# Moving the low-half subtractions of Q, V and the output weights in the attention loop from VectorE to GpSimd

A Trainium2 kernel in raw Bass, reviewed for correctness before it was run.

## The reference

~~~python
import jax, jax.numpy as jnp
from jax import lax
import numpy as np
D_MODEL = 1024
BATCH = 1
SEQ = 1024
DEPTH = 2
N_A_LAYERS = DEPTH // 2
N_B_LAYERS = DEPTH - N_A_LAYERS
CHUNK = 128
SGU_WIDTH = D_MODEL
SGU_GROUPS = 8
SGU_GROUP_DIM = SGU_WIDTH // SGU_GROUPS
HEAD_DIM = 64
N_Q_HEADS = D_MODEL // HEAD_DIM
N_KV_HEADS = 4
Q_PER_KV = N_Q_HEADS // N_KV_HEADS
WINDOW = 128
BLOCK = WINDOW
D_FF = ((8 * D_MODEL // 3 + 255) // 256) * 256
CONV_WIDTH = 3
EPS = 1e-6
kernel_name = "yoco_gmlp_swa_sink_convffn"
def rms_norm(x, g):
    xf = x.astype(jnp.float32)
    y = xf * lax.rsqrt(jnp.mean(xf * xf, axis=-1, keepdims=True) + EPS)
    return (y * g.astype(jnp.float32)).astype(x.dtype)
def alibi_slopes(n_heads):
    h = jnp.arange(1, n_heads + 1, dtype=jnp.float32)
    return jnp.exp2(-8.0 * h / n_heads)
def causal_depthwise_conv(h, w, b):
    c = h.shape[-1]
    y = lax.conv_general_dilated(
        h, w[:, None, :].astype(h.dtype), window_strides=(1,),
        padding=[(CONV_WIDTH - 1, 0)], dimension_numbers=("NWC", "WIO", "NWC"),
        feature_group_count=c)
    return y + b.astype(h.dtype)
def conv_ffn(x, g_norm, w_in, conv_w, conv_b, w_out):
    h = rms_norm(x, g_norm)
    hu = causal_depthwise_conv(h @ w_in, conv_w, conv_b)
    gate, up = jnp.split(hu, 2, axis=-1)
    return (jax.nn.silu(gate) * up) @ w_out
def chunked_sgu(x, g_norm, w_in, g_v, w_s, b_s, w_out):
    b, s, _ = x.shape
    nc = s // CHUNK
    h = rms_norm(x, g_norm)
    z = jax.nn.gelu(h @ w_in, approximate=False)
    u, v = jnp.split(z, 2, axis=-1)
    v = rms_norm(v, g_v).reshape(b, nc, CHUNK, SGU_GROUPS, SGU_GROUP_DIM)
    tril = jnp.tril(jnp.ones((CHUNK, CHUNK), dtype=bool))
    w_causal = jnp.where(tril[None], w_s, 0).astype(v.dtype)
    sv = jnp.einsum("gts,bnsgc->bntgc", w_causal, v) + b_s.T.astype(v.dtype)[None, None, :, :, None]
    y = u.reshape(b, nc, CHUNK, SGU_GROUPS, SGU_GROUP_DIM) * sv
    return y.reshape(b, s, SGU_WIDTH) @ w_out
def to_band(t):
    b, s, hk, hd = t.shape
    blk = t.reshape(b, s // BLOCK, BLOCK, hk, hd)
    prev = jnp.pad(blk[:, :-1], ((0, 0), (1, 0), (0, 0), (0, 0), (0, 0)))
    return jnp.concatenate([prev, blk], axis=2)
def shared_kv(x, g_kv, w_kv, g_k):
    b, s, _ = x.shape
    kv = rms_norm(x, g_kv) @ w_kv
    k, v = jnp.split(kv, 2, axis=-1)
    k = rms_norm(k.reshape(b, s, N_KV_HEADS, HEAD_DIM), g_k)
    v = v.reshape(b, s, N_KV_HEADS, HEAD_DIM)
    return to_band(k), to_band(v)
def swa_sink_attention(x, k_band, v_band, g_norm, w_q, g_q, sinks, w_o):
    b, s, _ = x.shape
    nb = s // BLOCK
    q = (rms_norm(x, g_norm) @ w_q).reshape(b, s, N_Q_HEADS, HEAD_DIM)
    q = rms_norm(q, g_q).reshape(b, nb, BLOCK, N_KV_HEADS, Q_PER_KV, HEAD_DIM)
    logits = jnp.einsum("bntkgd,bnskd->bnkgts", q, k_band).astype(jnp.float32)
    logits = logits * (HEAD_DIM ** -0.5)
    t_idx = jnp.arange(BLOCK)[:, None]
    j_idx = jnp.arange(2 * BLOCK)[None, :]
    dist = t_idx + BLOCK - j_idx
    in_window = (dist >= 0) & (dist < WINDOW)
    first_blk = (jnp.arange(nb) == 0)[:, None, None] & (j_idx < BLOCK)[None]
    mask = in_window[None] & ~first_blk
    slopes = alibi_slopes(N_Q_HEADS).reshape(N_KV_HEADS, Q_PER_KV)
    bias = -slopes[:, :, None, None] * dist.astype(jnp.float32)[None, None]
    logits = jnp.where(mask[None, :, None, None], logits + bias[None, None], -jnp.inf)
    sink = sinks.astype(jnp.float32).reshape(N_KV_HEADS, Q_PER_KV)[None, None, :, :, None, None]
    m = jnp.maximum(jnp.max(logits, axis=-1, keepdims=True), sink)
    p = jnp.exp(logits - m)
    denom = jnp.sum(p, axis=-1, keepdims=True) + jnp.exp(sink - m)
    p = (p / denom).astype(v_band.dtype)
    o = jnp.einsum("bnkgts,bnskd->bntkgd", p, v_band).reshape(b, s, N_Q_HEADS * HEAD_DIM)
    return o @ w_o
def setup_inputs(seed: int = 0) -> dict:
    key = jax.random.key(seed)
    ks = jax.random.split(key, 20)
    def nrm(k, shape, scale):
        return jax.random.normal(k, shape, jnp.float32) * scale
    def gain(k, shape):
        return 1.0 + 0.1 * jax.random.normal(k, shape, jnp.float32)
    qd = N_Q_HEADS * HEAD_DIM
    return {
        "x": nrm(ks[0], (BATCH, SEQ, D_MODEL), 1.0),
        "a_norm": gain(ks[1], (N_A_LAYERS, D_MODEL)),
        "a_w_in": nrm(ks[2], (N_A_LAYERS, D_MODEL, 2 * SGU_WIDTH), D_MODEL ** -0.5),
        "a_v_norm": gain(ks[3], (N_A_LAYERS, SGU_WIDTH)),
        "a_w_s": nrm(ks[4], (N_A_LAYERS, SGU_GROUPS, CHUNK, CHUNK), CHUNK ** -0.5),
        "a_b_s": gain(ks[5], (N_A_LAYERS, SGU_GROUPS, CHUNK)),
        "a_w_out": nrm(ks[6], (N_A_LAYERS, SGU_WIDTH, D_MODEL), SGU_WIDTH ** -0.5),
        "f_norm": gain(ks[7], (DEPTH, D_MODEL)),
        "f_w_in": nrm(ks[8], (DEPTH, D_MODEL, 2 * D_FF), D_MODEL ** -0.5),
        "f_conv_w": nrm(ks[9], (DEPTH, CONV_WIDTH, 2 * D_FF), CONV_WIDTH ** -0.5),
        "f_conv_b": nrm(ks[10], (DEPTH, 2 * D_FF), 0.02),
        "f_w_out": nrm(ks[11], (DEPTH, D_FF, D_MODEL), D_FF ** -0.5),
        "kv_norm": gain(ks[12], (D_MODEL,)),
        "w_kv": nrm(ks[13], (D_MODEL, 2 * N_KV_HEADS * HEAD_DIM), D_MODEL ** -0.5),
        "k_norm": gain(ks[14], (HEAD_DIM,)),
        "b_norm": gain(ks[15], (N_B_LAYERS, D_MODEL)),
        "b_w_q": nrm(ks[16], (N_B_LAYERS, D_MODEL, qd), D_MODEL ** -0.5),
        "b_q_norm": gain(ks[17], (N_B_LAYERS, HEAD_DIM)),
        "b_sinks": nrm(ks[18], (N_B_LAYERS, N_Q_HEADS), 1.0),
        "b_w_o": nrm(ks[19], (N_B_LAYERS, qd, D_MODEL), qd ** -0.5),
    }
def reference(x, a_norm, a_w_in, a_v_norm, a_w_s, a_b_s, a_w_out,
              f_norm, f_w_in, f_conv_w, f_conv_b, f_w_out,
              kv_norm, w_kv, k_norm,
              b_norm, b_w_q, b_q_norm, b_sinks, b_w_o):
    k_band = None
    v_band = None
    for layer in range(DEPTH):
        if layer < N_A_LAYERS:
            i = layer
            x = x + chunked_sgu(x, a_norm[i], a_w_in[i], a_v_norm[i], a_w_s[i], a_b_s[i], a_w_out[i])
        else:
            j = layer - N_A_LAYERS
            x = x + swa_sink_attention(x, k_band, v_band, b_norm[j], b_w_q[j], b_q_norm[j],
                                       b_sinks[j], b_w_o[j])
        x = x + conv_ffn(x, f_norm[layer], f_w_in[layer], f_conv_w[layer], f_conv_b[layer],
                         f_w_out[layer])
        if layer == N_A_LAYERS - 1:
            k_band, v_band = shared_kv(x, kv_norm, w_kv, k_norm)
    return x
_drawn_inputs = setup_inputs
def setup_inputs(seed=0):
    import zlib
    import numpy as np
    out = dict(_drawn_inputs(seed))
    spreads = {}
    factors = {'f_conv_b': 3.245, 'k_norm': 3.597, 'b_norm': 3.514, 'b_q_norm': 3.514, 'b_sinks': 8.0}
    for name, (base, spread) in spreads.items():
        noise = np.random.default_rng([zlib.crc32(name.encode()), seed]).standard_normal(out[name].shape)
        drawn = base * np.exp(spread * noise) if base else spread * noise
        out[name] = __import__('jax').numpy.asarray(drawn.astype(out[name].dtype))
    for name, factor in factors.items():
        out[name] = (out[name] * factor).astype(out[name].dtype)
    return out
~~~

## The kernel before

This version passed the check below.

Parts that the change does not touch are left out, as marked.

~~~python
from contextlib import ExitStack
import concourse.bass as bass
from concourse import mybir
P = 128
D = 1024
T = 1024
KT = D // P
NCH = T // P
HALF = T // 2
HD = 64
NKV = 4
QPK = 4
FF = 2816
FT = FF // P
PAIRS = FT // 2
HB = 1024
RING = 3
EPS = 1e-6
MASKED = 1e30
ALU = mybir.AluOpType
ACT = mybir.ActivationFunctionType
F32 = mybir.dt.float32
F32R = mybir.dt.float32r
AX_X = mybir.AxisListType.X
COL_A_NORM = 0
COL_F_NORM = COL_A_NORM + KT
COL_KV_NORM = COL_F_NORM + 2 * KT
COL_B_NORM = COL_KV_NORM + KT
COL_A_V = COL_B_NORM + KT
COL_QG = COL_A_V + KT
COL_KG = COL_QG + 1
COL_SINK = COL_KG + 1
COL_CONV = COL_SINK + 16
N_PARAM = COL_CONV + 2 * 4 * 2 * FT
FFN_SLOTS = (0, 2, 1)
R_BANK = (3, 6)
LOADS_BEFORE_KV = 3 * KT // 2 + 2 * FT // 2
ADDED = (0, 14, 30, 44)
OUTS_A = 2 * KT
OUTS_F = OUTS_A + PAIRS * 2 * KT
COLS_ALL = (D + 2 * NKV * HD + D) // 512
TILES_A = KT // 2
BANKS_B = [OUTS_F // 4 + NKV * KT] * 2 + [OUTS_F // 4] * 2
BANKS_ALL = [n + PAIRS * KT // 2 for n in BANKS_B]
# ... lines 45 to 47 left out
class Count:
    def __init__(self, start=0):
        self.start, self.n, self.i, self.stride, self.first = start, 0, None, 0, 0
    def add(self, k=1):
        self.n += k
        return self.now()
    def now(self, off=0):
        v = self.start + self.n + off
        return v if self.i is None else self.i * self.stride + v
    def some(self):
        return self.i is not None or self.start + self.n > 0
    def enter(self, i, stride, first=0):
        self.start, self.n = self.start + self.n - first * stride, 0
        self.i, self.stride, self.first = i, stride, first
    def leave(self, trips):
        assert self.n == self.stride, (self.n, self.stride)
        self.start += self.stride * (trips + self.first)
        self.n, self.i = 0, None
def build(nc, x_t, w_av, w_au, w_ao, w_f_in, w_f_out, w_kv, w_q, w_o, w_s, b_s, params, out_t):
    ctx = ExitStack()
    with ctx:
        def sem(name):
            return ctx.enter_context(nc.semaphore(name))
        def sb(name, shape, dt, where=None):
            return (where or ctx).enter_context(nc.sbuf_tensor(name, shape, dt))
# ... lines 73 to 128 left out
        banks = ctx.enter_context(nc.psum_tensor("banks", [P, 8, HALF], F32))
        def flat(b0, n):
            return banks[:, b0:b0 + n, :].rearrange("p b t -> p (b t)")
        def twice(ap):
            return ap.unsqueeze(2).broadcast_to([P, ap.shape[1], 2, HD])
        w_landed = [sem(f"w_landed{s}") for s in range(RING)]
# ... lines 135 to 212 left out
        def _(sp):
            use = [Count() for _ in range(RING)]
            def load(slot, src):
                n = use[slot]
                if n.some():
                    sp.wait_ge(w_ready[slot], n.now())
                sp.dma_start(w_raw[:, slot, :], src).then_inc(w_landed[slot], 16)
                n.add()
            sp.dma_start(par[:, :], params).then_inc(par_landed, 16)
# ... lines 222 to 268 left out
            for half in range(2):
                tok = slice(half * HALF, (half + 1) * HALF)
                for dt in range(KT):
                    o = half * KT + dt
                    sp.wait_ge(out_free[o % 4], BANKS_ALL[o % 4] - 3 + o // 4)
                    sp.dma_start(out_t[dt * P:(dt + 1) * P, tok], xT[:, dt, tok]).then_inc(out_stored, 16)
            sp.wait_ge(out_stored, 16 * 2 * KT)
        @block.gpsimd
        def _(pool):
            nc.gpsimd.memset(ones[:, :], 1.0).then_inc(ones_done, 1)
            nc.gpsimd.memset(ident[:, :], 0.0).then_inc(consts_done, 1)
            pool.wait_ge(consts_done, 1)
            nc.gpsimd.affine_select(out=ident[:, :], in_=ident[:, :], compare_op=ALU.not_equal, fill=1.0,
                                    base=0, pattern=[[-1, P]], channel_multiplier=1).then_inc(consts_done, 1)
            for s in range(2):
                pool.sem_inc(cols_free[s], 1)
            pool.wait_ge(ws_landed, 16)
            w_in = ug[:, 0, :].rearrange("p (g t) -> p g t", g=8)
            nc.gpsimd.affine_select(out=w_in, in_=w_in, compare_op=ALU.is_ge, fill=0.0, base=0,
                                    pattern=[[0, 8], [1, P]], channel_multiplier=-1).then_inc(consts_done, 1)
            hh = Count()
            def h_odd(h_hi, h_lo):
                for half in range(2):
                    tok = slice(half * HALF, (half + 1) * HALF)
                    for k in range(1, KT, 2):
                        pool.wait_ge(h_hi_done, hh.add(2))
                        nc.gpsimd.tensor_tensor(h_lo[:, k, tok], h_f[:, 1, :], h_hi[:, k, tok].bitcast(F32),
                                                ALU.subtract).then_inc(h_ready[1], 1)
            h_odd(h_hi_a, h_lo_a)
            h_odd(h_hi_f, h_lo_f)
            use = [Count(LOADS_BEFORE_KV), Count(LOADS_BEFORE_KV)]
            def gains(col):
                for s in range(2):
                    w = w_raw[:, s, :].rearrange("p (k c) -> p k c", k=4)
                    pool.wait_ge(w_landed[s], use[s].add() * 16)
                    nc.gpsimd.tensor_tensor(w, w, par[:, col + 4 * s:col + 4 * s + 4].unsqueeze(2)
                                            .broadcast_to([P, 4, 256]), ALU.mult).then_inc(w_scaled[s], 1)
            gains(COL_KV_NORM)
            h_odd(h_hi_b, h_lo_b)
            gains(COL_KV_NORM)
            with pool.Fori(0, 4) as i:
                for c in use:
                    c.enter(i, 1)
                gains(COL_B_NORM)
                for c in use:
                    c.leave(4)
            for s in range(2):
                pool.wait_ge(w_landed[s], use[s].add() * 16)
                pool.sem_inc(w_scaled[s], 1)
            pool.wait_ge(cols_free[0], 1 + COLS_ALL)
            pool.wait_ge(cols_free[1], 1 + COLS_ALL)
            nc.gpsimd.iota(dist[:, :, :], pattern=[[-P, 2], [-1, P]], base=P, channel_multiplier=1,
                           allow_small_or_imprecise_dtypes=True).then_inc(consts_done, 1)
            pool.wait_ge(consts_done, 4)
            nc.gpsimd.affine_select(out=dist[:, 0, :], in_=dist[:, 0, :], compare_op=ALU.is_gt, fill=MASKED,
                                    base=0, pattern=[[1, P]], channel_multiplier=-1).then_inc(consts_done, 1)
            nc.gpsimd.affine_select(out=dist[:, 1, :], in_=dist[:, 1, :], compare_op=ALU.is_ge, fill=MASKED,
                                    base=0, pattern=[[-1, P]], channel_multiplier=1).then_inc(consts_done, 1)
            for h in range(NKV * QPK):
                last = nc.gpsimd.memset(slopes[:, h:h + 1], -(2.0 ** (-8.0 * (h + 1) / (NKV * QPK))))
            last.then_inc(consts_done, 1)
            blk = Count()
            def probabilities(n):
                b0 = 1 if n == 0 else 0
                pool.wait_ge(den_done, blk.add())
                p = lg[:, n % 2, :, b0:2, :].rearrange("p h b s -> p h (b s)")
                nc.gpsimd.tensor_tensor(p, p, small[:, 4 + n % 2, 16:20].unsqueeze(2)
                                        .broadcast_to([P, QPK, P * (2 - b0)]), ALU.mult).then_inc(p_done, 1)
            with pool.Fori(0, NKV) as j:
                blk.enter(j, NCH)
                for n in range(NCH):
                    probabilities(n)
                blk.leave(NKV)
            h_odd(h_hi_f, h_lo_f)
        @block.scalar
        def _(act):
            use = [Count() for _ in range(RING)]
            def split(slot, landed=w_landed, by=16):
                act.wait_ge(landed[slot], use[slot].add() * by)
                nc.scalar.activation(w_hi[:, slot, :], w_raw[:, slot, :], ACT.Copy).then_inc(w_hi_done[slot], 1)
            def split_scaled(slot):
                act.wait_ge(w_scaled[slot], use[slot].add() - LOADS_BEFORE_KV)
                nc.scalar.activation(w_hi[:, slot, :], w_raw[:, slot, :], ACT.Copy).then_inc(w_hi_done[slot], 1)
            def square(norm, half, k):
                j = 7 * half + k - 1
                if k and j >= 2:
                    act.wait_ge(sq_added, ADDED[norm] + j - 1)
                nc.scalar.activation(sqs[:, j % 2, :] if k else acc[:, half, :],
                                     xT[:, k, half * HALF:(half + 1) * HALF], ACT.Square).then_inc(sq_done, 1)
            def root(norm, half):
                c = slice(4 * half, 4 * half + 4)
                act.wait_ge(rec_done, 2 * norm + half + 1)
                nc.scalar.activation(small[:, 2, c], small[:, 3, c], ACT.Sqrt).then_inc(root_done, 1)
            def h_upper(norm, half, k, h_hi):
                act.wait_ge(h_f32, 16 * norm + 8 * half + k + 1)
                nc.scalar.activation(h_hi[:, k, half * HALF:(half + 1) * HALF], h_f[:, k % 2, :],
                                     ACT.Copy).then_inc(h_hi_done, 1)
            def norm_halves(norm, h_hi, ready, mid, late):
                for k in range(KT):
                    ready(0, k)
                    square(norm, 0, k)
                mid()
                root(norm, 0)
                for k in range(3):
                    ready(1, k)
                    square(norm, 1, k)
                for k in range(KT):
                    h_upper(norm, 0, k, h_hi)
                    if k + 3 < KT:
                        ready(1, k + 3)
                        square(norm, 1, k + 3)
                root(norm, 1)
                late()
                for k in range(KT):
                    h_upper(norm, 1, k, h_hi)
            def loop(first, trips, counts, body):
                with act.Fori(first, first + trips) as i:
                    for c, st in counts:
                        c.enter(i, st, first)
                    body(i)
                    for c, st in counts:
                        c.leave(trips)
            def x_ready(half, k):
                if k == 0:
# ... lines 393 to 404 left out
            def v_body(i):
                for s in range(2):
                    split_pair(s, split)
                    cb = i * 2 + s
                    nc.scalar.activation(v_sb[:, :, bass.ds(cb * 256, 256)],
                                         flat(4 * s, 4).rearrange("p (n c) -> p n c", c=256),
                                         ACT.Gelu).then_inc(cols_free[s], 1)
            loop(0, 2, [(use[0], 2), (use[1], 2), (cols[0], 1), (cols[1], 1), (halves, 2)], v_body)
            act.wait_ge(vr_rec, 1)
            nc.scalar.activation(small[:, 2, 0:NCH], small[:, 3, 0:NCH], ACT.Sqrt).then_inc(vr_root, 1)
# ... lines 415 to 426 left out
            def mixed(g):
                act.wait_ge(mix_full, g_n.add())
                nc.scalar.activation(nrm[:, 1, :].rearrange("p (n t) -> p n t", t=P),
                                     flat(4, 4).rearrange("p (n t) -> p n t", t=2 * P)[:, :, P:2 * P],
                                     ACT.Copy, scale=par[:, bass.ds(g + COL_A_V, 1)]).then_inc(mix_gain, 1)
            vn_upper(1)
            gate(0, None)
# ... lines 434 to 442 left out
            def y_upper(g):
                act.wait_ge(y_done, g + 1)
                nc.scalar.activation(h_hi_a[:, bass.ds(g, 1), :].rearrange("p a (n t) -> p (a n) t", t=P),
                                     v_sb[:, :, bass.ds(g * P, P)], ACT.Copy).then_inc(y_hi_done, 1)
            y_upper(0)
            y_upper(1)
# ... lines 449 to 471 left out
            def ffn(layer):
                conv = COL_CONV + layer * 8 * FT
                def tap(s, dst, tile):
                    act.wait_ge(tile_full[s], tiles[s].add())
                    nc.scalar.activation(dst, flat(2 * s, 2), ACT.Identity,
                                         bias=par[:, bass.ds(tile + (conv + 6 * FT), 1)],
                                         scale=par[:, bass.ds(tile + (conv + 4 * FT), 1)]).then_inc(tap_done[s], 1)
                def gate_tap(s, i):
                    if silus.some():
# ... lines 481 to 560 left out
            def q_upper(j, n):
                nc.scalar.activation(q2[:, :, 0, :],
                                     q_sb[:, bass.ds(j, 1), n, :].rearrange("p a (h d) -> p (a h) d", d=HD),
                                     ACT.Copy).then_inc(q2_hi_done, 1)
            def q_copy(off):
                act.wait_ge(qT_full, blk.now(off))
                nc.scalar.activation(qT[:, :, :].rearrange("p h t -> p (h t)"), flat(6, 1),
                                     ACT.Copy).then_inc(qT_done, 1)
# ... lines 569 to 573 left out
            def o_upper(m):
# ... lines 575 to 579 left out
                last.then_inc(o_hi_done, 1)
            def v_upper(j, part):
                t = slice(4 * part, 4 * part + 4)
                nc.scalar.activation(vd_hi[:, t, :, :], twice(vv_sb[:, t, bass.ds(j * HD, HD)]),
                                     ACT.Copy).then_inc(vd_hi_done, 1)
            def core(j, first):
                nc.scalar.activation(kdup[:, :, :, :], twice(k_sb[:, :, bass.ds(j * HD, HD)]),
                                     ACT.Copy).then_inc(kdup_done, 1)
                q_upper(j, 0)
                if not first:
                    p_upper(6)
                act.wait_ge(kT_full, grp.add())
                nc.scalar.activation(kT_hi[:, :], flat(0, 2), ACT.Copy,
                                     scale=small[:, 5, 0:1]).then_inc(kT_hi_done, 1)
# ... lines 594 to 644 left out
        def _(dve):
            use = [Count() for _ in range(RING)]
            steps = Count()
            def link(ins):
                ins.then_inc(dve_step, 1)
                dve.wait_ge(dve_step, steps.add())
            def split(slot):
                dve.wait_ge(w_hi_done[slot], use[slot].add())
                nc.vector.tensor_tensor(w_lo[:, slot, :], w_raw[:, slot, :], w_hi[:, slot, :].bitcast(F32),
                                        ALU.subtract).then_inc(w_ready[slot], 1)
            def refine(r, root, mean, tmp):
                link(nc.vector.tensor_tensor(tmp, root, root, ALU.mult))
# ... lines 657 to 694 left out
            def h_lower(norm, half, k, h_hi, h_lo):
                tok = slice(half * HALF, (half + 1) * HALF)
                dve.wait_ge(h_hi_done, 16 * norm + 8 * half + k + 1)
                nc.vector.tensor_tensor(h_lo[:, k, tok], h_f[:, 0, :], h_hi[:, k, tok].bitcast(F32),
                                        ALU.subtract).then_inc(h_ready[0], 1)
            def h_tiles(norm, half, h_hi, h_lo, gain):
                for k in range(KT):
# ... lines 702 to 704 left out
            def norm_halves(norm, h_hi, h_lo, gain, add0, add1, mid, late):
# ... lines 706 to 729 left out
                h_tiles(norm, 1, h_hi, h_lo, gain)
            def loop(first, trips, counts, body):
                with dve.Fori(first, first + trips) as i:
                    for c, st in counts:
# ... lines 734 to 752 left out
            nc.vector.tensor_tensor(wst[:, :, 1, :], ug[:, 0, :].rearrange("p (g t) -> p g t", g=8),
                                    wst[:, :, 0, :].bitcast(F32), ALU.subtract).then_inc(ws_ready, 1)
            cols = [Count(1), Count(1)]
            v_sq = nrm[:, 0:2, :].rearrange("p a (n c) -> p (a n) c", c=256)
# ... lines 757 to 774 left out
            def normalised(g, n):
# ... lines 776 to 780 left out
                nc.vector.tensor_tensor(vn_lo[:, :, :], vf, vn_hi[:, :, :].bitcast(F32),
                                        ALU.subtract).then_inc(vn_ready, 1)
            def mixed(g, s):
                dve.wait_ge(mix_gain, g_n.add())
# ... lines 785 to 807 left out
            def y_lower(g):
                dve.wait_ge(y_hi_done, g + 1)
                nc.vector.tensor_tensor(h_lo_a[:, bass.ds(g, 1), :].rearrange("p a (n t) -> p (a n) t", t=P),
                                        v_sb[:, :, bass.ds(g * P, P)],
                                        h_hi_a[:, bass.ds(g, 1), :].rearrange("p a (n t) -> p (a n) t", t=P)
                                        .bitcast(F32), ALU.subtract).then_inc(y_ready, 1)
            y_lower(0)
            y_lower(1)
# ... lines 816 to 840 left out
            def ffn(layer):
# ... lines 842 to 859 left out
                def product_lower(s):
                    dve.wait_ge(c_hi_done, lo_n.add())
                    nc.vector.tensor_tensor(c_lo_f[:, s, :], u_sb[:, s, :], c_hi_f[:, s, :].bitcast(F32),
                                            ALU.subtract).then_inc(c_ready, 1)
                if layer:
                    split(s2)
# ... lines 866 to 868 left out
                def body(i):
# ... lines 870 to 882 left out
                    add_pair_outs(1)
                loop(1, PAIRS - 1, [(use[0], 2), (use[1], 2), (use[2], 2), (tap_n[0], 2), (tap_n[1], 2),
                                    (hi_n, 2), (lo_n, 2), (steps, 4)] + [(c, 4) for c in outs], body)
                split(s1)
                product(0, PAIRS - 1)
# ... lines 888 to 890 left out
                product_lower(1)
            ffn(0)
            norm_halves(2, h_hi_b, h_lo_b, None, lambda dt: add_out(dt % 4, dt, 0),
                        lambda dt: add_out(dt % 4, dt, 1), lambda: split(0), lambda: split(1))
            heads = Count()
            def head_norm(s, dst):
                n = heads.add()
                dve.wait_ge(hsq_done, n)
                link(nc.vector.tensor_reduce(small[:, 1, :],
                                             nrm[:, 0:2, :].rearrange("p a (h d) -> p (a h) d", d=HD),
                                             AX_X, ALU.add))
                link(nc.vector.tensor_scalar(small[:, 1, :], small[:, 1, :], 1.0 / HD, EPS, ALU.mult, ALU.add))
                nc.vector.reciprocal(small[:, 3, :], small[:, 1, :]).then_inc(hms_done, 1)
                dve.wait_ge(hroot, n)
                refine(small[:, 2, :], small[:, 2, :], small[:, 1, :], small[:, 3, :])
                nc.vector.tensor_tensor(dst, flat(4 * s, 4).rearrange("p (h d) -> p h d", d=HD),
                                        small[:, 2, :].unsqueeze(2).broadcast_to([P, NCH * QPK, HD]),
                                        ALU.mult).then_inc(cols_free[s], 1)
            split(0)
            split(1)
            head_norm(0, k_sb[:, :, :].rearrange("p n (h d) -> p (n h) d", d=HD))
            split(0)
            split(1)
            def q_body(i):
                for s in range(2):
                    split(0)
                    split(1)
                    head_norm(s, q_sb[:, bass.ds(i * 2 + s, 1), :, :]
                              .rearrange("p a n (h d) -> p (a n h) d", d=HD))
            loop(0, 2, [(use[0], 2), (use[1], 2), (heads, 2), (steps, 10)], q_body)
            nc.vector.scalar_tensor_tensor(out=small[:, 5, 0:1], in0=par[:, COL_QG:COL_QG + 1],
                                           scalar=float(HD) ** -0.5, in1=par[:, COL_KG:COL_KG + 1],
                                           op0=ALU.mult, op1=ALU.mult).then_inc(gain_ready, 1)
            dve.wait_ge(gain_ready, 1)
            dve.wait_ge(consts_done, 7)
            blk, grp = Count(), Count()
            sinks = small[:, 5, 4:8]
            top, negm, sink_arg = small[:, 4, 0:4], small[:, 6, 0:4], small[:, 6, 4:8]
            sums, sink_exp = small[:, 7, 0:4], small[:, 7, 4:8]
            def q_lower(j, n, off):
                dve.wait_ge(q2_hi_done, blk.now(off))
                nc.vector.tensor_tensor(q2[:, :, 1, :],
                                        q_sb[:, bass.ds(j, 1), n, :].rearrange("p a (h d) -> p (a h) d", d=HD),
                                        q2[:, :, 0, :].bitcast(F32), ALU.subtract).then_inc(q2_ready, 1)
            def p_lower(m):
                st = slice(1 if m == 0 else 0, 2)
                dve.wait_ge(pT_hi_done, blk.now(-1))
                nc.vector.tensor_tensor(pT_lo[:, st, :], banks[:, 2 + st.start:4, :],
                                        pT_hi[:, st, :].bitcast(F32), ALU.subtract).then_inc(pT_ready, 1)
            def o_lower(m):
                dve.wait_ge(o_hi_done, blk.now(-1))
                o_ps = banks[:, 7, :].rearrange("p (m e t) -> p m e t", m=2, e=2)
                for e in range(2):
                    part = slice(e * HD, (e + 1) * HD)
                    last = nc.vector.tensor_tensor(o_lo[part, :, m * P:(m + 1) * P], o_ps[part, :, e, :],
                                                   o_hi[part, :, m * P:(m + 1) * P].bitcast(F32), ALU.subtract)
                last.then_inc(o_ready, 1)
            def v_lower(j, part, n):
                t = slice(4 * part, 4 * part + 4)
                dve.wait_ge(vd_hi_done, n)
                nc.vector.tensor_tensor(vd_lo[:, t, :, :], twice(vv_sb[:, t, bass.ds(j * HD, HD)]),
                                        vd_hi[:, t, :, :].bitcast(F32), ALU.subtract).then_inc(vd_ready, 1)
            def add_step_outs(n, which=(0, 1)):
                for w in which:
                    half, dt = step_outs(n)[w]
                    add_out(dt % 2, dt, half)
            vds = Count()
            def core(j, first):
                q_lower(j, 0, 1)
                if not first:
                    p_lower(6)
                nc.vector.tensor_copy(sinks, par[:, bass.ds(j * QPK + COL_SINK, QPK)])
                for h in range(QPK):
                    last = nc.vector.tensor_scalar(bias_j[:, h, :, :], dist[:, :, :],
                                                   slopes[:, bass.ds(j * QPK + h, 1)], None, ALU.mult)
                last.then_inc(bias_done, 1)
                dve.wait_ge(kT_hi_done, grp.add())
                nc.vector.scalar_tensor_tensor(out=kT_lo[:, :], in0=flat(0, 2), scalar=small[:, 5, 0:1],
                                               in1=kT_hi[:, :].bitcast(F32), op0=ALU.mult,
                                               op1=ALU.subtract).then_inc(kT_ready, 1)
                if not first:
                    add_step_outs(0, (0,))
                v_lower(j, 0, vds.add())
                if not first:
                    o_lower(6)
                dve.wait_ge(bias_done, grp.now())
                q_lower(j, 1, 2)
                for n in range(NCH):
                    old = n >= 2 or (n == 1 and not first)
                    b0 = 1 if n == 0 else 0
                    dve.wait_ge(lg_full, blk.now(1))
                    if n >= 2 or not first:
                        dve.wait_ge(pT_full, blk.now(-1))
                    nc.vector.memset(small[:, 4, 28:29], 0.0)
                    for h in range(QPK):
                        last = nc.vector.tensor_tensor_reduce(
                            lg[:, n % 2, h, b0:2, :].rearrange("p b s -> p (b s)"),
                            banks[:, h // 2, h % 2 * 256:h % 2 * 256 + P * (2 - b0)],
                            bias_j[:, h, b0:2, :].rearrange("p b s -> p (b s)"),
                            1.0, sinks[:, h:h + 1], ALU.add, ALU.max, top[:, h:h + 1])
                    last.then_inc(lg_done, 1)
                    dve.wait_ge(lg_done, blk.now(1))
                    link(nc.vector.tensor_scalar(negm, top, -1.0, None, ALU.mult))
                    nc.vector.tensor_tensor(sink_arg, negm, sinks, ALU.add).then_inc(negm_done, 1)
                    if old:
                        p_lower((n - 2) % NCH)
                    if n + 2 < NCH:
                        q_lower(j, n + 2, 3)
                    if not first or n >= 6:
                        add_step_outs(n, (0, 1) if n else (1,))
                    dve.wait_ge(exp_done, blk.now(1))
                    link(nc.vector.tensor_tensor(small[:, 4, 8:12], sums, sink_exp, ALU.add))
                    nc.vector.reciprocal(small[:, 4 + n % 2, 16:20], small[:, 4, 8:12]).then_inc(den_done, 1)
                    if old:
                        o_lower((n - 2) % NCH)
                    if n == 1:
                        v_lower(j, 1, vds.add())
                    if not first:
                        if n == 4:
                            split(0)
                        if n == 6:
                            split(1)
                    blk.add()
            core(0, True)
            loop(1, NKV - 1, [(use[0], 1), (use[1], 1), (blk, NCH), (grp, 1), (steps, 2 * NCH), (vds, 2),
                              (outs[0], NCH), (outs[1], NCH)], lambda j: core(j, False))
            p_lower(6)
            add_step_outs(0)
            o_lower(6)
            blk.add()
            p_lower(7)
            add_step_outs(1)
            o_lower(7)
            norm_halves(3, h_hi_f, h_lo_f, COL_F_NORM + KT, nothing,
                        lambda dt: add_out(dt % 2, dt, 1), lambda: split(2), lambda: split(0))
            ffn(1)
            for half in range(2):
                for dt in range(KT):
                    add_out(dt % 4, dt, half)
        @block.tensor
        def _(pe):
            use = [Count() for _ in range(RING)]
            def loop(first, trips, counts, body):
                with pe.Fori(first, first + trips) as i:
                    for c, st in counts:
                        c.enter(i, st, first)
                    body(i)
                    for c, st in counts:
                        c.leave(trips)
            def mean(norm, half, added):
                pe.wait_ge(sq_added, added)
                for t in range(4):
                    mm = nc.tensor.matmul(banks[:, R_BANK[half], t:t + 1], acc[:, half, t * P:(t + 1) * P],
                                          ones[:, 0:1], start=True, stop=True)
                mm.then_inc(ms_full, 1)
            def spread(norm, half):
                pe.wait_ge(diag_done, 2 * norm + half + 1)
                nc.tensor.matmul(banks[:, R_BANK[half], :], ones[:, :], acc[:, half, :], start=True,
                                 stop=True).then_inc(r_full, 1)
            def h_wait(norm, half, k):
                pe.wait_ge(h_ready[k % 2], 8 * norm + 4 * half + k // 2 + 1)
            def three(out, w_h, w_l, m_h, m_l, start, stop, **kw):
                nc.tensor.matmul(out, w_h, m_h, start=start, stop=False, **kw)
                nc.tensor.matmul(out, w_h, m_l, start=False, stop=False, **kw)
                return nc.tensor.matmul(out, w_l, m_h, start=False, stop=stop, **kw)
            cols = [Count(1), Count(1)]
            def columns(s, h_hi, h_lo, norm=None, then=None):
                pe.wait_ge(cols_free[s], cols[s].now())
                for half in range(2):
                    for kh in range(2):
                        if half == 0:
                            pe.wait_ge(w_ready[kh], use[kh].add())
                        for n in range(4 * half, 4 * half + 4):
                            bank, c0 = 4 * s + n // 2, n % 2 * 256
                            for k4 in range(4):
                                k = 4 * kh + k4
                                if norm is not None and n % 4 == 0:
                                    h_wait(norm, half, k)
                                mm = three(banks[:, bank, c0:c0 + 256],
                                           h_hi[:, k, n * P:(n + 1) * P], h_lo[:, k, n * P:(n + 1) * P],
                                           w_hi[:, kh, k4 * 256:(k4 + 1) * 256], w_lo[:, kh, k4 * 256:(k4 + 1) * 256],
                                           k == 0 and n % 2 == 0, k == KT - 1, skip_group_check=True)
                        if half:
                            mm.then_inc(cols_full[s] if kh else cols_half, 1)
# ... lines 1075 to 1077 left out
            tiles = [Count(), Count()]
            def rows(slot, s, h_hi, h_lo):
                pe.wait_ge(w_ready[slot], use[slot].add())
                if tiles[s].some():
                    pe.wait_ge(tile_free[s], tiles[s].now())
                for half in range(2):
                    tok = slice(half * HALF, (half + 1) * HALF)
                    for k in range(KT):
                        mm = three(banks[:, 2 * s + half, :], w_hi[:, slot, k * P:(k + 1) * P],
# ... lines 1087 to 1090 left out
            def first_rows(norm, slots, h_hi, h_lo, then):
                pe.wait_ge(w_ready[slots[0]], use[slots[0]].add())
                pe.wait_ge(w_ready[slots[1]], use[slots[1]].add())
                for half in range(2):
                    tok = slice(half * HALF, (half + 1) * HALF)
# ... lines 1096 to 1108 left out
            def out_bank(b, pieces):
# ... lines 1110 to 1114 left out
                outs[b].add()
            def pair_out(b, slot, d, half, c_hi, c_lo):
                tok = slice(half * HALF, (half + 1) * HALF)
                out_bank(b, [(w_hi[:, slot, k * 512 + d * P:k * 512 + (d + 1) * P],
                              w_lo[:, slot, k * 512 + d * P:k * 512 + (d + 1) * P],
                              c_hi[:, k, tok], c_lo[:, k, tok]) for k in range(2)])
            def pair_outs(slot, c_hi, c_lo):
                pe.wait_ge(w_ready[slot], use[slot].add())
                for d in range(4):
                    for half in range(2):
# ... lines 1125 to 1157 left out
            def o_tile(s, y_wait):
                pe.wait_ge(w_ready[s], use[s].add())
                for b in (2 * s, 2 * s + 1):
                    if outs[b].some():
# ... lines 1162 to 1182 left out
            def ffn(norm, then):
# ... lines 1184 to 1196 left out
                pe.wait_ge(c_ready, pairs.add(2))
                pe.wait_ge(w_ready[s1], use[s1].add())
                pe.wait_ge(w_ready[s2], use[s2].add())
            def tail_out(half, dt):
                pair_out(dt % 4, (s1, s2)[dt // 4], dt % 4, half, c_hi_f, c_lo_f)
# ... lines 1202 to 1226 left out
            blk, grp = Count(), Count()
            def q_transpose(off):
                pe.wait_ge(q2_ready, blk.now(off))
                for h in range(QPK):
                    mm = nc.tensor.transpose(banks[:, 6, h * P:(h + 1) * P],
                                             q2[:, h, :, :].rearrange("p a d -> p (a d)").bitcast(F32),
                                             ident[:, :])
                mm.then_inc(qT_full, 1)
            def logits(n, off):
                pe.wait_ge(qT_done, blk.now(off))
                if n:
                    pe.wait_ge(lg_done, blk.now(off - 1))
                k0 = max(n - 1, 0) * P
                for h in range(QPK):
# ... lines 1241 to 1244 left out
            def weighted(m, wait_o):
# ... lines 1246 to 1248 left out
                if m in (0, 4):
                    pe.wait_ge(vd_ready, grp.now() * 2 - (1 if m == 0 else 0))
                keys = (1,) if m == 0 else (0, 1)
                for b in keys:
# ... lines 1253 to 1266 left out
            def step_out(n, which):
                half, dt = step_outs(n)[which]
                if which == 0:
                    if n == 0 or n == 6:
                        slot = 1 if n == 0 else 0
                        pe.wait_ge(w_ready[slot], use[slot].add())
                    if n == 6:
                        pe.wait_ge(o_ready, blk.now(-2))
                    if n == 2:
                        pe.wait_ge(o_ready, blk.now(-2))
                attn_out(half, dt)
            def core(j, first):
                if not first:
                    step_out(0, 0)
                    pe.wait_ge(lg_done, blk.now())
                pe.wait_ge(kdup_done, grp.add())
                for n in range(NCH):
                    mm = nc.tensor.transpose(banks[:, n // 4, n % 4 * P:(n % 4 + 1) * P],
# ... lines 1285 to 1287 left out
                if not first:
                    weighted(6, True)
                    p_transpose(7)
                pe.wait_ge(kT_ready, grp.now())
                logits(0, 1)
                for n in range(NCH):
# ... lines 1294 to 1324 left out
def kernel(**inputs):
# ... lines 1326 to 1338 left out
    params = np.concatenate(
        [per_tile(a["a_norm"]), per_tile(a["f_norm"]), per_tile(a["kv_norm"]), per_tile(a["b_norm"]),
         per_tile(a["a_v_norm"]), np.tile(a["b_q_norm"].reshape(HD, 1), (2, 1)),
         np.tile(a["k_norm"].reshape(HD, 1), (2, 1)), np.tile(a["b_sinks"].reshape(1, -1), (P, 1)), *conv], 1)
# ... lines 1343 to 1359 left out
    for name, array in arrays.items():
        feeds[f"in_{name}"] = np.ascontiguousarray(array)
        args.append(nc.dram_tensor(f"in_{name}", array.shape, F32, kind="ExternalInput").ap())
    args.append(nc.dram_tensor("out_t", (D, T), F32, kind="ExternalOutput").ap())
# ... lines 1364 to 1367 left out
~~~

## The change

In the attention loop VectorE carries the softmax bookkeeping, the low-half splits and the residual adds, while GpSimd only normalises probabilities. The change gives GpSimd the three low-half subtractions whose operands all lie in SBUF: `q_lower`, `v_lower` and the `split` of the output-projection weights. GpSimd gets its own `core` with a peeled first group and a loop over the other three. VectorE keeps the splits that read PSUM and advances its weight counters past the loads it no longer handles.

~~~diff
--- before.py
+++ after.py
@@ -326,20 +326,53 @@
                                     base=0, pattern=[[-1, P]], channel_multiplier=1).then_inc(consts_done, 1)
             for h in range(NKV * QPK):
                 last = nc.gpsimd.memset(slopes[:, h:h + 1], -(2.0 ** (-8.0 * (h + 1) / (NKV * QPK))))
             last.then_inc(consts_done, 1)
-            blk = Count()
+            blk, vds = Count(), Count()
+            def q_lower(j, n, off):
+                pool.wait_ge(q2_hi_done, blk.now(off))
+                nc.gpsimd.tensor_tensor(q2[:, :, 1, :],
+                                        q_sb[:, bass.ds(j, 1), n, :].rearrange("p a (h d) -> p (a h) d", d=HD),
+                                        q2[:, :, 0, :].bitcast(F32), ALU.subtract).then_inc(q2_ready, 1)
+            def v_lower(j, part):
+                t = slice(4 * part, 4 * part + 4)
+                pool.wait_ge(vd_hi_done, vds.add())
+                nc.gpsimd.tensor_tensor(vd_lo[:, t, :, :], twice(vv_sb[:, t, bass.ds(j * HD, HD)]),
+                                        vd_hi[:, t, :, :].bitcast(F32), ALU.subtract).then_inc(vd_ready, 1)
+            def split(slot):
+                pool.wait_ge(w_hi_done[slot], use[slot].add())
+                nc.gpsimd.tensor_tensor(w_lo[:, slot, :], w_raw[:, slot, :], w_hi[:, slot, :].bitcast(F32),
+                                        ALU.subtract).then_inc(w_ready[slot], 1)
             def probabilities(n):
                 b0 = 1 if n == 0 else 0
-                pool.wait_ge(den_done, blk.add())
+                pool.wait_ge(den_done, blk.now(1))
                 p = lg[:, n % 2, :, b0:2, :].rearrange("p h b s -> p h (b s)")
                 nc.gpsimd.tensor_tensor(p, p, small[:, 4 + n % 2, 16:20].unsqueeze(2)
                                         .broadcast_to([P, QPK, P * (2 - b0)]), ALU.mult).then_inc(p_done, 1)
-            with pool.Fori(0, NKV) as j:
-                blk.enter(j, NCH)
+            def core(j, first):
+                q_lower(j, 0, 1)
+                v_lower(j, 0)
+                q_lower(j, 1, 2)
                 for n in range(NCH):
+                    if n + 2 < NCH:
+                        q_lower(j, n + 2, 3)
                     probabilities(n)
-                blk.leave(NKV)
+                    if n == 1:
+                        v_lower(j, 1)
+                    if not first:
+                        if n == 4:
+                            split(0)
+                        if n == 6:
+                            split(1)
+                    blk.add()
+            core(0, True)
+            counts = ((blk, NCH), (vds, 2), (use[0], 1), (use[1], 1))
+            with pool.Fori(1, NKV) as j:
+                for c, n in counts:
+                    c.enter(j, n, 1)
+                core(j, False)
+                for c, n in counts:
+                    c.leave(NKV - 1)
             h_odd(h_hi_f, h_lo_f)
         @block.scalar
         def _(act):
             use = [Count() for _ in range(RING)]
@@ -926,13 +959,8 @@
             blk, grp = Count(), Count()
             sinks = small[:, 5, 4:8]
             top, negm, sink_arg = small[:, 4, 0:4], small[:, 6, 0:4], small[:, 6, 4:8]
             sums, sink_exp = small[:, 7, 0:4], small[:, 7, 4:8]
-            def q_lower(j, n, off):
-                dve.wait_ge(q2_hi_done, blk.now(off))
-                nc.vector.tensor_tensor(q2[:, :, 1, :],
-                                        q_sb[:, bass.ds(j, 1), n, :].rearrange("p a (h d) -> p (a h) d", d=HD),
-                                        q2[:, :, 0, :].bitcast(F32), ALU.subtract).then_inc(q2_ready, 1)
             def p_lower(m):
                 st = slice(1 if m == 0 else 0, 2)
                 dve.wait_ge(pT_hi_done, blk.now(-1))
                 nc.vector.tensor_tensor(pT_lo[:, st, :], banks[:, 2 + st.start:4, :],
@@ -944,20 +972,13 @@
                     part = slice(e * HD, (e + 1) * HD)
                     last = nc.vector.tensor_tensor(o_lo[part, :, m * P:(m + 1) * P], o_ps[part, :, e, :],
                                                    o_hi[part, :, m * P:(m + 1) * P].bitcast(F32), ALU.subtract)
                 last.then_inc(o_ready, 1)
-            def v_lower(j, part, n):
-                t = slice(4 * part, 4 * part + 4)
-                dve.wait_ge(vd_hi_done, n)
-                nc.vector.tensor_tensor(vd_lo[:, t, :, :], twice(vv_sb[:, t, bass.ds(j * HD, HD)]),
-                                        vd_hi[:, t, :, :].bitcast(F32), ALU.subtract).then_inc(vd_ready, 1)
             def add_step_outs(n, which=(0, 1)):
                 for w in which:
                     half, dt = step_outs(n)[w]
                     add_out(dt % 2, dt, half)
-            vds = Count()
             def core(j, first):
-                q_lower(j, 0, 1)
                 if not first:
                     p_lower(6)
                 nc.vector.tensor_copy(sinks, par[:, bass.ds(j * QPK + COL_SINK, QPK)])
                 for h in range(QPK):
@@ -969,13 +990,11 @@
                                                in1=kT_hi[:, :].bitcast(F32), op0=ALU.mult,
                                                op1=ALU.subtract).then_inc(kT_ready, 1)
                 if not first:
                     add_step_outs(0, (0,))
-                v_lower(j, 0, vds.add())
                 if not first:
                     o_lower(6)
                 dve.wait_ge(bias_done, grp.now())
-                q_lower(j, 1, 2)
                 for n in range(NCH):
                     old = n >= 2 or (n == 1 and not first)
                     b0 = 1 if n == 0 else 0
                     dve.wait_ge(lg_full, blk.now(1))
@@ -993,27 +1012,20 @@
                     link(nc.vector.tensor_scalar(negm, top, -1.0, None, ALU.mult))
                     nc.vector.tensor_tensor(sink_arg, negm, sinks, ALU.add).then_inc(negm_done, 1)
                     if old:
                         p_lower((n - 2) % NCH)
-                    if n + 2 < NCH:
-                        q_lower(j, n + 2, 3)
                     if not first or n >= 6:
                         add_step_outs(n, (0, 1) if n else (1,))
                     dve.wait_ge(exp_done, blk.now(1))
                     link(nc.vector.tensor_tensor(small[:, 4, 8:12], sums, sink_exp, ALU.add))
                     nc.vector.reciprocal(small[:, 4 + n % 2, 16:20], small[:, 4, 8:12]).then_inc(den_done, 1)
                     if old:
                         o_lower((n - 2) % NCH)
-                    if n == 1:
-                        v_lower(j, 1, vds.add())
-                    if not first:
-                        if n == 4:
-                            split(0)
-                        if n == 6:
-                            split(1)
                     blk.add()
             core(0, True)
-            loop(1, NKV - 1, [(use[0], 1), (use[1], 1), (blk, NCH), (grp, 1), (steps, 2 * NCH), (vds, 2),
+            for c in use[:2]:
+                c.add(NKV - 1)
+            loop(1, NKV - 1, [(blk, NCH), (grp, 1), (steps, 2 * NCH),
                               (outs[0], NCH), (outs[1], NCH)], lambda j: core(j, False))
             p_lower(6)
             add_step_outs(0)
             o_lower(6)
~~~

## The check

The check is the build for the chip, then a run in the instruction-level simulator with its race detector on. The run must end, and the outputs must be finite and agree with the reference within bounds. The ways it can end:

A. it passes
B. a data race: two accesses to the same memory (SBUF, PSUM or DRAM) that nothing orders, a PSUM bank conflict among them
C. a semaphore race: a wait that different increments can meet, or an increment or clear that is not ordered with a wait and can change what the wait sees
D. deadlock or hang: instructions wait on each other for ever, whether the build finds the cycle, the simulator stops, or the run times out
E. NaN or inf turns up in an output or on the way
F. wrong values: finite, but they differ from the reference by more than the check allows
G. a read of memory that was never written or still holds another tile's data, or an access out of bounds
H. the build refuses the kernel: no space, an operand or instruction that the hardware rules do not allow, or a check of the builder such as low-precision accumulation
I. the chip stops the program with an error

## The review, before the run

**Weight-slot counts.** `LOADS_BEFORE_KV` is 12 + 22 = 34. GpSimd's `use` goes to 36 after two `gains(COL_KV_NORM)`, 40 after the four-trip loop and 41 after the unscaled pair. VectorE also reaches 41: 35 in `norm_halves(2, ...)`, then 36, 37, and 38 to 41 in `q_body`. In the new loop `enter(j, 1, 1)` gives 40 + j + 1, so the `w_hi_done` waits are 42, 43, 44. VectorE's `c.add(NKV - 1)` makes 44, and its later `split(0)` waits for 45. Slot 1 is alike.

**`w_ready[0]` and `w_ready[1]` now have two incrementers.** This is the least trusted place. GpSimd's 42nd increment follows `w_hi_done` 42, which follows load 42, and SP issues that load only after `sp.wait_ge(w_ready[slot], n.now())` at 41. VectorE's 45th follows GpSimd's 44th the same way. The increments are totally ordered, so no wait is ambiguous.

**Other counts.** `q_lower` runs for blocks 0, 1 and 2 to 7: eight `q2_ready` per group, with waits 8j+1, 8j+2 and 8j+n+3. `probabilities` waits for 8j+n+1. `v_lower` waits for 2j+1 and 2j+2. Every `leave` assertion holds (8, 2, 1, 1). VectorE's `steps` stride of 16 still matches, because no moved operation used `link`.

**`q2`.** ScalarE rewrites the high half only after the previous transposes, which `q_copy` observes through `qT_full`. GpSimd waits for `q2_hi_done`, so its low-half write follows the same transposes. Bank 6 is safe along that chain. At the first group GpSimd has already waited for both `cols_free` at 1 + 5, so `q_sb` is complete and VectorE has finished reading banks 0 to 7.

**`vd_lo`.** PE reads `vd_hi` and `vd_lo` in the same `weighted` groups. Whatever lets ScalarE overwrite `vd_hi` also covers `vd_lo`, because `v_lower` waits for `vd_hi_done`.

**`w_lo`.** GpSimd's `split(0)` follows `probabilities(4)`, hence `den_done`. VectorE raises that after `add_step_outs(4, ...)`, which consumed PE's earlier outputs. `split(1)` after block 6 has the same protection. `w_raw` is reloaded only after `w_ready`.

**Orderings VectorE used to lend through `q2_ready`.**
- Logits banks keep `lg_done` and `kT_ready`.
- The probability banks keep `pT_ready`.
- Outputs keep `o_ready`, and the residual banks their own handshake.
- `lg` reuse keeps `pT_full`; `negm` and `sums` keep `exp_done`.
- ScalarE's read of the K gain in `small[:, 5, 0:1]` happens after `kT_full`. PE appears to raise that before any Q transpose, so it should not have leaned on `q_lower`. ScalarE's own `gain_ready` wait is in unseen lines, a small doubt.

**Deadlock.** GpSimd's order is q0, v0, q1, q2, p0, q3, p1, v1, q4, p2, and so on. The moved operations keep their old relative order. Each p(n) depends only on earlier GpSimd work and `den_done(n)`. Every operation now placed behind p(n) formerly stood after `den_done(n)` in VectorE's stream. Each operation placed ahead of p(n) stood before it. The new edges therefore close no cycle, and the removed ones only loosen the order.

**Operands.** The Trainium skill's PSUM page bars GpSimd from PSUM. The moved inputs `q_sb`, `q2`, `vv_sb`, `vd_hi`, `w_raw` and `w_hi` are all in SBUF, while `p_lower` and `o_lower`, which read `banks`, stay on VectorE. `h_odd` already writes low halves by the same GpSimd subtract with a bitcast. The broadcast in `twice` has three free dimensions and was accepted on VectorE. Register-held offsets on GpSimd operands are new here; j comes from GpSimd's own loop.

**Between Q7 cores.** The GPSIMD page warns of stale reads across partitions. Every moved operation is elementwise on its own partitions.

**Numerics.** It is the same fp32 subtraction on the same data, and every low half is written before its reader's semaphore.

A 87%, B 4%, C 3%, D 2%, E 0.5%, F 1%, G 0.5%, H 2%, I 0%.
Forecast: A.

## The result

The version passed the check.

## Which parts matter

Each of these was run through the same check:

- the change without its part at lines 337 to 934 (from `with pool.Fori(0, NKV) as j:`) of the kernel before: was refused by the build ("AssertionError: (0, 8) /   line 1362, in kernel: build(nc, *args) /   line 276, in build: @block.gpsimd")
- the change without its part at lines 948 to 952 (from `def v_lower(j, part, n):`) of the kernel before: passed the check

## Why

The moved work kept three things: its order, its semaphore counts and its protection against early overwrites. The passing run, with its race detector on, covers the lines left out above. The accounts of slips below are reasoning unless a run is named.

**Stream order.** VectorE used to run, per group, `q_lower` 0, `v_lower` part 0, then `q_lower` 1 and 2 to 7. `v_lower` part 1 came in step 1, and, in the groups after the first, the two weight splits in steps 4 and 6. GpSimd runs them in that order with `probabilities(n)` between.
- `q_lower(j, n + 2, 3)` stands ahead of `probabilities(n)`. Before the change VectorE passed the same `q2_hi_done` wait before it raised `den_done` for block n. So that wait could not depend on `den_done` or `p_done` of block n. The same holds of every other moved call that stands ahead of `probabilities(n)`.
- Everything placed behind `probabilities(n)` formerly stood after `den_done` of block n.

No new edge can therefore close a cycle.

**Counts per trip.** `probabilities` no longer advances `blk`; it waits on `blk.now(1)`, and `core` calls `blk.add()` once per block. With one advance per block, the three `q_lower` offsets make blocks 0, 1 and n+2 wait for 8j+1, 8j+2 and 8j+n+3. The run that kept the old GpSimd loop was refused with "AssertionError: (0, 8)". Nothing counted in that trip, while `leave` expects 8. This shows that the new loop and the new counting belong together; it says nothing about races.

**`w_ready[0]` and `w_ready[1]`.** These have two incrementers now. VectorE raises them to 41, GpSimd raises 42, 43 and 44, and VectorE resumes at 45. SP's `sp.wait_ge(w_ready[slot], n.now())` requires 41 before load 42. That load must be split by ScalarE before GpSimd's wait on `w_hi_done` at 42 passes. The hand-back at 45 follows 44 by the same chain.

VectorE must skip the three loads, which `c.add(NKV - 1)` does. Without it, the next `split(0)` would wait for `w_hi_done` 42, already met, and could subtract an attention weight in place of the FFN weight (not run).

**Low halves overwritten while PE reads.**
- `q2`: each transpose reads both halves through `q2[:, h, :, :].rearrange("p a d -> p (a d)")`. Whatever orders ScalarE's next high-half write after the transposes also orders GpSimd, which waits for `q2_hi_done`.
- `vd_lo`: part 1 formerly came after `o_lower` of the previous group's block 7, for which VectorE had waited on `o_hi_done`. That edge is gone. The guard that the printed lines show is `vd_hi_done`, raised after ScalarE rewrites the matching `vd_hi`. Its call sites are left out; the clean run supports it.
- `w_lo`: `split(0)` follows `probabilities(4)`, hence `den_done` of that block. VectorE raises that after `add_step_outs(4, ...)`. `split(1)` has the same cover at 6.

**First inputs.** The waits on `cols_free` at 1 + `COLS_ALL` = 6, already in GpSimd's stream, come after `q_sb` and the columns are complete.

**Deleted VectorE helper.** The run that left `def v_lower(j, part, n):` on VectorE passed. Nothing calls it there, so its deletion has no effect on the program.

**Not settled.** No run removed a single wait, the `c.add` line or the `w_lo` ordering. Which of these edges are strictly needed, and whether the kernel became faster, is not shown.

## On a chip

The pass leaves speed on a chip open: by the Trainium skill's SBUF page, a VectorE instruction with two SBUF inputs and a GpSimd instruction that reads SBUF exclude each other on a shared port, and the moved subtractions all read SBUF. That page describes blocking there, not wrong data; no chip run is shown.

## The review in hindsight

The forecast was right. The broadest step was the deadlock argument: operations behind p(n) "formerly stood after `den_done(n)`", and those ahead of it stood before. It rules out a new cycle for every moved call at once without the hidden ScalarE lines; it does not cover overwrites.

The count of `w_ready` through 41, 44 and 45 settled the place it trusted least. It also checked that `c.add(NKV - 1)` makes VectorE wait for 45.

One step was thinner than it read. The list of orderings that VectorE used to lend covers only those through `q2_ready`. It omits the old place of `v_lower` part 1, behind `o_lower` of the previous group's last block. The `vd_lo` paragraph does supply the replacement guard, `vd_hi_done`, but does not say that an edge had been removed. The doubt about `gain_ready` was fairly marked as resting on unseen lines, and the run closed it.

## What to carry to other kernels

When work moves between engines, compare the two streams call by call: each moved wait should keep its side of the signals that the new engine's other work depends on. List what the old engine had already waited for at that place, and find the semaphore that now gives the same order. If a semaphore gains a second incrementer, show with numbers that each hand-over is ordered, and advance the old engine's counter past what it no longer does. A count that moves out of a helper must reappear in the loop; here the stride assertion refused the build when the old loop was kept.
